# A change to a kernel

A Trainium2 kernel in raw Bass. Each change is traced through the code before it is run; then its result is given, and at the end why.

## The inputs

From the reference program:

~~~python
D_MODEL = 1024
BATCH = 1
SEQ = 256
DEPTH = 1
ATTN_HEADS = 8
HEAD_DIM = 64
ATTN_WIDTH = ATTN_HEADS * HEAD_DIM
Q_BLOCK = 128
POOL_WINDOWS = (2, 4, 8, 16)
POOL_GROUPS = len(POOL_WINDOWS)
POOL_WIDTH = D_MODEL - ATTN_WIDTH
POOL_GROUP_DIM = POOL_WIDTH // POOL_GROUPS
IN_WIDTH = 3 * ATTN_WIDTH + ATTN_HEADS + POOL_WIDTH
N_EXPERT_GROUPS = 4
EXPERTS_PER_GROUP = 8
TOP_K_EXPERT = 2
D_EXPERT = 256
N_MOD = 6
EPS = 1e-6
NEG_INF = -1e30
FGATE_BIAS_INIT = 3.0
CHUNK = 64
SB_HEADS = 8
SB_HEAD_DIM = 64
SB_WIDTH = SB_HEADS * SB_HEAD_DIM
HG_HEADS = 4
HG_HEAD_DIM = 128
HG_WIDTH = HG_HEADS * HG_HEAD_DIM
N_BRANCH = 2
D_FF = 4 * D_MODEL
IN_COLS = 3 * SB_WIDTH + 4 * HG_WIDTH + N_BRANCH * D_MODEL
_drawn_inputs = setup_inputs
def setup_inputs(seed=0):
    out = dict(first_inputs(seed))
    for name, value in second_inputs(seed + 1).items():
        if name != "x":
            out[name + "_2"] = value
    return out
def setup_inputs(seed=0):
    import zlib
    import numpy as np
    out = dict(_drawn_inputs(seed))
    spreads = {}
    factors = {'norm_mix_g': 6.121,
     'norm_ffn_g': 4.22,
     'b_fgate': 47.405,
     'b_router_group': 8.0,
     'b_router_expert': 8.0,
     'b_gate_2': 6.14,
     'lb_logits_2': 3.237,
     'hg_norm_g_2': 3.585}
    for name, (base, spread) in spreads.items():
        noise = np.random.default_rng([zlib.crc32(name.encode()), seed]).standard_normal(out[name].shape)
        drawn = base * np.exp(spread * noise) if base else spread * noise
        out[name] = __import__('jax').numpy.asarray(drawn.astype(out[name].dtype))
    for name, factor in factors.items():
        out[name] = (out[name] * factor).astype(out[name].dtype)
    return out
~~~

## The kernel

This version passes the check below. Parts that the changes do not touch are left out, as marked.

~~~python
import concourse.bass as bass
from concourse import mybir
from contextlib import ExitStack, contextmanager
import numpy as np
D = 1024
NE = 32
LIM = 32
# ... lines 8 to 18 stand in the diff
    t = {}
    t["ident"] = (p == f)
# ... lines 21 to 25 left out
    t["negst"] = np.where(p < f, 0.0, -1e30)
    t["st01"] = (p < f)
# ... lines 28 to 33 stand in the diff
        h = 1 << l
        m.append((p // (2 * h) == f // (2 * h)) & (p % (2 * h) < h) & (f % (2 * h) >= h))
    t["hgm"] = np.concatenate(m, 1)
    t["reset"] = np.broadcast_to((np.arange(256) % 64 != 0), (128, 256))
    return np.ascontiguousarray(np.concatenate([np.asarray(t[n], np.float32) for n, _ in CONSTS], 1))
# ... lines 39 to 56 left out
    def last(self):
        return self.sem, self.n
class Uncounted:
    def then_inc(self, sem, n):
        return self
# ... lines 62 to 75 left out
def flat(x):
    return x.rearrange("p a b -> p (a b)")
def build(nc, a, out):
# ... lines 79 to 81 left out
    with root:
        def tensors(ctx):
            return lambda name, shape, dt=fp: ctx.enter_context(nc.sbuf_tensor(name, shape, dt))
# ... lines 85 to 89 left out
        raw = [sb(f"raw{i}", [128, 2048]) for i in range(NR)]
        halves = ExitStack()
        whi = [tensors(halves)(f"whi{i}", [128, 2048], fr) for i in range(NS)]
        wlo = [tensors(halves)(f"wlo{i}", [128, 2048], fr) for i in range(NS)]
        halves.close()
        raw += [sb(f"raw{NR + i}", [128, 2048]) for i in range(2 * NS)]
        cst = sb("cst", [128, NCONST])
        C, o_ = {}, 0
# ... lines 98 to 100 left out
        X = sb("X", [128, 2, 1024])
        GT = sb("GT", [128, 2048])
        GTM, GTF = GT[:, 0:1024], GT[:, 1024:2048]
        both = ExitStack()
        XH = tensors(both)("XH", [128, 8, 256], fr)
        XL = tensors(both)("XL", [128, 8, 256], fr)
# ... lines 107 to 111 left out
        XT = sb("XT", [128, 8, 256])
        cc = sb("cc", [128, 8])
        ce = sb("ce", [128, 8])
        cact = sb("cact", [128, 8])
        gcol = sb("gcol", [128, 4, 8])
        badc = sb("badc", [128, 48])
        mcol = sb("mcol", [128, 5, 8])
        acol = sb("acol", [128, 2, 8])
# ... lines 120 to 126 left out
        p1 = ExitStack()
# ... lines 128 to 142 stand in the diff
        lf = t1("lf", [128, 2, 8])
        lt = t1("lt", [128, 2, 8])
# ... lines 145 to 147 left out
        SEL = t1("SEL", [16, 8], fr)
        one = t1("one", [128, 128], fr)
# ... lines 150 to 156 stand in the diff
        p2 = ExitStack()
        t2 = tensors(p2)
# ... lines 159 to 237 left out
        w_in, w_out = a["w_in_t"], a["w_out_t"]
        pieces = []
        def ada(b, k):
# ... lines 241 to 251 stand in the diff
            if y < NE // 4:
                pieces += [("exp", a["w_exp"], 4 * y + s, k) for k in range(2) for s in range(4)]
            if y:
                pieces += [("exp", a["w_exp"], 4 * y - 4 + s, 2) for s in range(4)]
        E1 = len(pieces)
# ... lines 257 to 270 left out
        split_no = {}
# ... lines 272 to 285 stand in the diff
            in_slot[k] = i
# ... lines 287 to 293 stand in the diff
        raw_landed = [sem(f"raw_landed{i}") for i in range(len(ring))]
        small = {n: sem(f"ld_{n}") for n in ("c", "first", "cst", "later", "badc", "g", "x", "wf", "bfg", "bands", "pw", "psc", "gtf",
# ... lines 296 to 300 left out
        def counter(name):
            steps.append(Steps(sem(name)))
# ... lines 303 to 309 stand in the diff
        x_pe, x_act, x_dve = counter("x_pe"), counter("x_act"), counter("x_dve")
# ... lines 311 to 313 left out
        def at(name):
            if counting[0]:
                return Steps.count.get(name, (hi_made.sem, 1))
            return Steps.count[name]
        def landed(i):
            return raw_landed[slot[i]], 16 * use[i]
        def loaded(name):
            return small[name], 16
        cur = {}
        bank_of, holder = {}, {}
        class Banks:
            def __init__(self, ids):
                self.ids, self.k = ids, 0
            def take(self, e, name):
                k = self.ids[self.k % len(self.ids)]
                self.k += 1
                if k in holder:
                    e.wait_ge(*at(("read", holder[k])))
                holder[k] = name
                bank_of[name] = k
                return ps[k]
        def bank(name):
            return ps[bank_of.get(name, 0)]
        def mm(e, o, l, r, start, stop):
            return e.matmul(o, l, r, start=start, stop=stop, skip_group_check=True)
        def mm3(e, o, l, r, start, stop):
            mm(e, o, l[0], r[0], start, False)
            mm(e, o, l[0], r[1], False, False)
            return mm(e, o, l[1], r[0], False, stop)
# ... lines 343 to 348 left out
        def sp_load(e, upto):
            while cur["sp"] < min(upto, NP):
# ... lines 351 to 353 left out
                r = ring[slot[i]]
# ... lines 355 to 361 stand in the diff
                    e.dma_start(r, w[b, k, :, :]).then_inc(raw_landed[slot[i]], 16)
        def sp_small(e, name, dst, src):
            e.dma_start(dst, src).then_inc(small[name], 16)
        def act_pieces(e, upto):
            while cur["act"] < upto:
# ... lines 367 to 370 left out
                if kind == "w":
                    j = split_no[i]
                    e.wait_ge(*landed(i))
                    if E1 <= i < E1 + NS:
# ... lines 375 to 394 stand in the diff
                cur["pool"] += 1
# ... lines 396 to 400 left out
        def dve_pieces(e, upto):
            while cur["dve"] < upto:
                i = cur["dve"]
                cur["dve"] += 1
                kind, w, b, k = pieces[i]
# ... lines 406 to 411 stand in the diff
            if b >= 10:
                d = GTF[:, 512 * (b % 2):512 * (b % 2) + 512]
                e.wait_ge(*loaded("gtf"))
                e.tensor_tensor(d, d, p[:, :], ALU.add).then_inc(*mix_dve(("read", ("ada", b)), ("mod", b)))
            else:
                d = mcol[:, b // 2, 4 * (b % 2):4 * (b % 2) + 4]
                e.wait_ge(*loaded("badc"))
                e.tensor_tensor(d, p[:, 0:4], badc[:, 4 * b:4 * b + 4], ALU.add).then_inc(
                    *mix_dve(("read", ("ada", b)), ("mod", b)))
        def pe_rows(e, banks, b, k):
            i = ai[(b, k)]
            p = banks.take(e, ("ada_rows", b)) if k == 0 else bank(("ada_rows", b))
            e.wait_ge(*at("crep"))
            e.wait_ge(*landed(i))
# ... lines 426 to 442 stand in the diff
            e.wait_ge(*steps_.last())
            e.activation(rs[:, t:t + 1], ss[:, t:t + 1], ACT.Ln, bias=C["eps"], scale=1.0 / D).then_inc(*steps_())
            e.wait_ge(*steps_.last())
# ... lines 446 to 448 left out
            e.tensor_scalar(dst[:, t, :], X[:, t, :], rs[:, t:t + 1], None, ALU.mult).then_inc(*steps_((name, "xn", t)))
        def pe_turn(e, banks, src, q, steps_, name):
            p = banks.take(e, (name, q))
            for c in (2 * q, 2 * q + 1):
                for t in range(2):
                    if c == 0 and name != "x0":
                        e.wait_ge(*at((name, "xn", t)))
                    i = turn(e, p[:, 256 * (c % 2) + 128 * t:256 * (c % 2) + 128 * t + 128], src[:, t, 128 * c:128 * c + 128])
            i.then_inc(*steps_((name, "turned", q)))
        def dve_columns(e, acols, bcols, steps_, name, parts=True):
# ... lines 459 to 472 left out
        def dve_low(e, q, steps_, name):
            sl = slice(2 * q, 2 * q + 2)
            e.wait_ge(*at((name, "H", q)))
            e.tensor_tensor(XL[:, sl, :], XT[:, sl, :], XH[:, sl, :], ALU.subtract).then_inc(*steps_((name, "ready", q)))
        def act_high(e, steps_, name, qs=range(4)):
            for q in qs:
# ... lines 479 to 509 stand in the diff
                for n in (2 * q, 2 * q + 1):
# ... lines 511 to 522 left out
        def token_major(e, banks, j, xname, steps_, name, between=None):
# ... lines 524 to 537 left out
        def act_copy(e, dst, scale, steps_, name):
            for q in range(2):
                e.wait_ge(*at((name, "mm", q)))
                e.activation(flat(dst[:, 2 * q:2 * q + 2, :]), bank((name, q))[:, :], ACT.Copy, scale=scale).then_inc(
                    *steps_(("read", (name, q)), (name, "out", q)))
# ... lines 543 to 545 left out
        def sp_mixer(e):
            sp_small(e, "c", cc[:, :], a["c_t"])
            sp_small(e, "x", X[:, :, :], a["x"][0].rearrange("(t p) d -> p t d", p=128))
# ... lines 549 to 567 stand in the diff
            e.activation(ce[:, :], cc[:, :], ACT.Exp, scale=-1.0).then_inc(*mix_act("ce"))
            for t in range(2):
# ... lines 570 to 609 stand in the diff
            act_heads(e, 0)
# ... lines 611 to 623 left out
            for g in range(2, 4):
# ... lines 625 to 630 stand in the diff
            e.wait_ge(*at(("mx", h)))
            if h >= 4:
                e.wait_ge(*at(("p_turned", h - 4)))
            for t, n, o in ((0, 128, 0), (1, 256, 128)):
                e.activation(Sp[h % 4][:, o:o + n], p[:, o:o + n], ACT.Exp, bias=mxs[:, h, t:t + 1], scale=-1.0,
                             accum_out=sms[:, h, t:t + 1]).then_inc(*mix_act(*[("soft", h), ("read", ("sc", h))] if t else []))
        def act_xt(e, qs):
# ... lines 638 to 644 stand in the diff
            e.wait_ge(*at(("band", g)))
            e.activation(dT[:, g, :], bank(("band", g))[:, 0:256], ACT.Copy).then_inc(*mix_act(("read", ("band", g)), ("dT", g)))
# ... lines 647 to 655 left out
        def dve_mixer(e):
# ... lines 657 to 662 left out
            e.tensor_tensor(cact[:, :], cc[:, :], ce[:, :], ALU.mult).then_inc(*mix_dve("cact"))
            e.wait_ge(*mix_dve.last())
            e.tensor_copy(crep[:, :, :], cact[:, :].rearrange("p (a b) -> p a b", b=1).broadcast_to([128, 8, 32])).then_inc(
                *mix_dve("crep"))
# ... lines 667 to 707 stand in the diff
            e.tensor_copy(FR[:, 128:384], p[0:16, 0:256]).then_inc(*mix_dve(("read", "frow"), "FR"))
# ... lines 709 to 711 left out
            dve_scale_probs(e, 0)
# ... lines 713 to 730 stand in the diff
            dve_scale_probs(e, 6)
            dve_scale_probs(e, 7)
            dve_cat(e, 1)
            dve_ada(e, 6)
            dve_probs(e, 4)
            dve_probs(e, 5)
            dve_ada(e, 7)
            dve_cat(e, 2)
            for g in range(2):
# ... lines 740 to 747 stand in the diff
            e.wait_ge(*mix_dve.last())
            e.scalar_tensor_tensor(out=AF, in0=mcol[:, 4, :], scalar=1.0, in1=gcol[:, 1, :], op0=ALU.add, op1=ALU.mult).then_inc(
# ... lines 750 to 756 left out
            for n in range(8):
                e.wait_ge(*at(("mix_sum", n)))
                e.wait_ge(*at(("x0", "T", n // 2)))
# ... lines 760 to 782 stand in the diff
            e.tensor_reduce(mxs[:, h, 0:1], p[:, 0:128], AX.X, ALU.min).then_inc(*mix_dve())
            e.tensor_reduce(mxs[:, h, 1:2], p[:, 128:384], AX.X, ALU.min).then_inc(*mix_dve(("mx", h)))
# ... lines 785 to 800 left out
        def dve_pooled(e, g):
# ... lines 802 to 805 left out
            e.wait_ge(*at(("catH", 4 + g)))
# ... lines 807 to 843 stand in the diff
                    mm(e, o, C["ones"], lf[:, 0, :], True, False)
# ... lines 845 to 877 stand in the diff
            pe_values(e, rest, 1)
            pe_ada(e, rest, 6)
            pe_band(e, rest, 0)
# ... lines 881 to 895 left out
            pe_values(e, rest, 3)
# ... lines 897 to 911 stand in the diff
                    for c in range(4):
                        pe_logits(e, c)
                if n == 7:
# ... lines 915 to 930 stand in the diff
        def pe_scores(e, banks, n):
            p = [banks.take(e, ("sc", 2 * n + r)) for r in range(2)]
            if n == 0:
# ... lines 934 to 937 left out
                e.wait_ge(*at("SEL"))
# ... lines 939 to 944 stand in the diff
                    rows_ = slice(64 * r, 64 * r + 64)
# ... lines 946 to 977 left out
        def pe_mix_part(e, n, kb):
# ... lines 979 to 992 left out
        def pe_back(e, n):
            e.wait_ge(*at(("x1", n)))
            for t in range(2):
                k = 4 + 2 * t + n // 4
                if n % 4 == 0:
                    if k in holder:
                        e.wait_ge(*at(("read", holder[k])))
                    holder[k] = ("acc", t)
                i = mm(e, ps[k][:, 128 * (n % 4):128 * (n % 4) + 128], XT[:, n, 128 * t:128 * t + 128], C["ident"], n % 4 == 0, False)
            i.then_inc(*mix_pe(("back", n)))
# ... lines 1003 to 1014 left out
        xi = {(pieces[i][2], pieces[i][3]): i for i in range(E0, E1)}
# ... lines 1016 to 1022 stand in the diff
        def act_moe(e):
# ... lines 1024 to 1033 left out
            for t in range(2):
# ... lines 1035 to 1042 stand in the diff
            e.activation(r2[4][:, :], r2[4][:, :], ACT.Exp).then_inc(*moe_act("ev_exp"))
# ... lines 1044 to 1158 left out
            e.tensor_copy(CN[:, :], p[:, 64:96]).then_inc(*step(("read", "rank")))
# ... lines 1160 to 1203 left out
        def pe_moe(e, banks):
# ... lines 1205 to 1210 left out
            mm(e, p[:, 64:96], C["ones"], MK[:, 1, :], False, True).then_inc(*moe_pe("ranked"))
# ... lines 1212 to 1220 stand in the diff
                    p = pe_gate_up(e, ub.take(e, ("gu", y)), y, 0)
# ... lines 1222 to 1668 left out
            e.tensor_scalar(NON, C["ones"], -1.0, None, ALU.mult).then_inc(*hyb_dve("non"))
# ... lines 1670 to 2001 left out
def kernel(**inputs):
# ... lines 2003 to 2006 left out
    def chunked(w):
        return w.reshape(w.shape[0] // 128, 128, w.shape[1]).transpose(1, 0, 2)
# ... lines 2009 to 2014 left out
    w_in = x["w_in"][0]
# ... lines 2016 to 2019 left out
    data = {
# ... lines 2021 to 2026 left out
# ... lines 2027 to 2035 stand in the diff
        "w_router": chunked(_np.concatenate([x["w_router_group"][0],
# ... lines 2037 to 2061 left out
~~~

## The check

Each version is built for the chip and then run in the instruction-level simulator with its race detector on. The run must end, and the outputs must be finite and agree with the reference within bounds. A version can fail by a data race, a semaphore race, a deadlock, NaN or inf, wrong values, a read of memory that it has not written, or a refusal by the build. The simulator fills memory that was never written with NaN and refuses most reads of bytes that still belong to an earlier tile.

## Change 1, to the kernel above

~~~diff
--- before.py
+++ after.py
@@ -8,11 +8,11 @@
 MORE = 64
 NR = 5
 NS = 4
-CONSTS = [("ident", 128), ("o32", 128), ("eps", 1), ("su", 128), ("ones", 128), ("neg", 256), ("maskA", 8),
+CONSTS = [("ident", 128), ("o32", 128), ("eps", 1), ("su", 128), ("ones", 128), ("neg", 256), ("maskA", 8), ("sel8", 8),
           ("iota1", 64), ("desc", 8), ("ui", 128), ("negst", 128), ("hgm", 1024), ("reset", 256), ("st01", 128)]
 NCONST = sum(n for _, n in CONSTS)
 NFIRST = 257
-NSOON = NFIRST + 520
+NSOON = NFIRST + 528
 def const_table():
     p = np.arange(128)[:, None]
     f = np.arange(128)[None, :]
@@ -28,6 +28,7 @@
     t["iota1"] = np.broadcast_to(np.arange(1, 65), (128, 64))
     t["desc"] = np.broadcast_to(np.arange(8, 0, -1), (128, 8))
     t["maskA"] = (p % 8 == np.arange(8)[None, :]) & (p < 16)
+    t["sel8"] = (p % 32 == np.arange(8)[None, :])
     t["eps"] = np.full((128, 1), 1e-6)
     m = [p == f]
     for l in range(7):
@@ -128,15 +129,22 @@
         t1 = tensors(p1)
         xn = t1("xn", [128, 2, 1024])
         bfg = t1("bfg", [128, 8])
-        wf = t1("wf", [128, 8, 8])
+        wf = t1("wf", [128, 8, 32])
         psc = t1("psc", [128, 4])
         crep = t1("crep", [128, 8, 32])
+        sooner = [ExitStack() for _ in range(3)]
+        early = [tensors(sooner[0])("early0", [128, 2048])]
+        sooner[0].close()
         qT = t1("qT", [128, 4, 256])
         kT = t1("kT", [128, 4, 256])
         vt = t1("vt", [128, 2, 512])
         ut = xn[:, 1, :].rearrange("p (a b) -> p a b", a=2)
+        early.append(tensors(sooner[1])("early1", [128, 2048]))
+        sooner[1].close()
         bands = t1("bands", [128, 4, 384])
         pw = t1("pw", [128, 4, 128])
+        early.append(tensors(sooner[2])("early2", [128, 2048]))
+        sooner[2].close()
         dT = t1("dT", [128, 4, 256])
         Sp = [t1(f"Sp{i}", [128, 384]) for i in range(4)]
         pT = [t1(f"pT{i}", [128, 384]) for i in range(2)] + [xn[:, 0, 384 * i:384 * i + 384] for i in range(2)]
@@ -150,7 +158,7 @@
         late = t1("late", [128, 384], fr)
         mxs = t1("mxs", [128, 8, 2])
         sms = t1("sms", [128, 8, 2])
-        acc = [t1(f"acc{i}", [128, 512]) for i in range(2)] + [flat(XT[:, 2 * i:2 * i + 2, :]) for i in range(2)]
+        acc = [t1(f"acc{i}", [128, 512]) for i in range(2)]
         p1.close()
         WR, WS = [GTM[:, 288 * i:288 * i + 288].rearrange("p (a b) -> p a b", a=8) for i in range(2)]
         RB, RS = GTM[:, 576:612], GTM[:, 612:648]
@@ -241,11 +249,14 @@
             return "ada", a["w_ada"], b, k
         def dense(w, b, k):
             return "w", w, b, k
-        pieces += [ada(0, 0), ada(0, 1), ada(2, 0), dense(w_in, 0, 0), ada(2, 1), dense(w_in, 1, 0), dense(w_in, 2, 0)]
-        pieces += [ada(1, 0), ada(1, 1), ada(3, 0), dense(w_in, 0, 1), ada(3, 1), dense(w_in, 1, 1)]
-        pieces += [dense(w_in, 2, 1), ada(4, 0), dense(w_in, 3, 0), ada(4, 1), dense(w_in, 3, 1), ada(5, 0), ada(5, 1)]
+        def quarter(v, f):
+            return "quarter", a["w_ada_q"], v, f
+        pieces += [quarter(0, 0), quarter(1, 0)] + [dense(w_in, b, 0) for b in range(3)]
+        pieces += [quarter(v, f) for f in (1, 2) for v in range(2)] + [dense(w_in, 0, 1), quarter(0, 3), quarter(1, 3)]
+        pieces += [dense(w_in, 1, 1), dense(w_in, 2, 1), ada(4, 0), dense(w_in, 3, 0), ada(4, 1), dense(w_in, 3, 1), ada(5, 0), ada(5, 1)]
         pieces += [dense(w_out, 0, 1), ada(6, 0), dense(w_out, 1, 1), ada(6, 1), ada(7, 0), ada(7, 1), ada(8, 0), ada(8, 1)]
         pieces += [dense(w_out, 0, 0), ada(9, 0), dense(w_out, 1, 0), ada(9, 1)] + [ada(b, k) for b in (10, 11) for k in range(2)]
+        qi = {(pieces[i][2], pieces[i][3]): i for i in range(len(pieces)) if pieces[i][0] == "quarter"}
         ai = {(pieces[i][2], pieces[i][3]): i for i in range(len(pieces)) if pieces[i][0] == "ada"}
         E0 = len(pieces)
         for y in range(NE // 4 + 1):
@@ -272,14 +283,21 @@
         for i in range(NP):
             if pieces[i][0] == "w":
                 split_no[i] = len(split_no)
-        ring = [r[:, :] for r in raw]
-        turns = [(E0 + k) % NR for k in range(NR)] + [NR + k + NS * h for k in range(NS) for h in range(2)] + [13, 14]
+        ring = [r[:, :] for r in raw] + [GT[:, :]] + [x[:, :] for x in early] + [flat(X[:, :, :])]
+        fixed = {qi[(0, 1)]: 15, qi[(1, 1)]: 16, qi[(0, 2)]: 17, qi[(1, 2)]: 18}
         slot, use, earlier, in_slot, last_exp = [], [], [], {}, {}
+        taken = 0
         for i in range(NP):
-            k = i % NR
+            if i == E0:
+                turns = [(taken + k) % NR for k in range(NR)] + [19] + [NR + k + NS * h for k in range(NS) for h in range(2)] + [13, 14]
             if pieces[i][0] == "exp":
-                k = turns[(i - E0) % 15 if i < E1 - 6 else i - E1 + 13]
+                k = turns[(i - E0) % 16]
                 last_exp[k] = i
+            elif i in fixed:
+                k = fixed[i]
+            else:
+                k = (taken if i < E0 else i) % NR
+                taken += 1
             earlier.append(in_slot.get(k))
             use.append(1 + slot.count(k))
             slot.append(k)
@@ -287,7 +305,7 @@
         def low_on_pool(i):
             j = split_no[i]
             if i < E0:
-                return j >= 8
+                return False
             if i < E1 + 20:
                 return i in (E1, E1 + 1, E1 + 4)
             return j % 3 == 0
@@ -303,7 +321,7 @@
             return steps[-1]
         hi_made = counter("hi_made")
         lo_dve, lo_pool = counter("lo_dve"), counter("lo_pool")
-        ada_pe, ada_act = counter("ada_pe"), counter("ada_act")
+        ada_pe, ada_act, ada_dve = counter("ada_pe"), counter("ada_act"), counter("ada_dve")
         mix_pe, mix_act, mix_dve = counter("mix_pe"), counter("mix_act"), counter("mix_dve")
         moe_pe, moe_act, moe_dve = counter("moe_pe"), counter("moe_act"), counter("moe_dve")
         rt_dve = counter("rt_dve")
@@ -355,7 +373,9 @@
                 if earlier[i] is not None:
                     e.wait_ge(*at(("freed", earlier[i])))
                 if kind == "exp":
-                    if slot[i] >= NR:
+                    if slot[i] == 19:
+                        e.wait_ge(*at(("x0", "turned", 3)))
+                    elif slot[i] >= NR:
                         e.wait_ge(*at(("wread", 8 + (slot[i] - NR) % NS if slot[i] < NR + 2 * NS else 11)))
                     e.dma_start(r, w[b, :, 2048 * k:2048 * k + 2048]).then_inc(raw_landed[slot[i]], 16)
                 else:
@@ -375,20 +395,28 @@
                         e.wait_ge(*at(("freed", last_exp[NR + j % NS])))
                     elif j >= NS:
                         e.wait_ge(*at(("wread", j - NS)))
-                    e.activation(whi[j % NS][:, :], r, ACT.Copy).then_inc(*hi_made(("hi", j)))
+                    for x in ([slice(0, 1024), slice(1024, 2048)] if j < 3 else [slice(0, 2048)]):
+                        e.activation(whi[j % NS][:, x], r[:, x], ACT.Copy).then_inc(*hi_made(("hi", j), ("hi", j, x.start // 1024)))
+        def act_quarter(e, f):
+            for v in range(2):
+                e.wait_ge(*at(("quarter", v, f)))
+                if f >= 2:
+                    e.wait_ge(*at(("quarter_read", f - 2)))
+                e.activation(acc[v][:, 256 * (f % 2):256 * (f % 2) + 256], bank(("quarter", v, f))[:, 0:256], ACT.Copy).then_inc(
+                    *ada_act(("read", ("quarter", v, f)), ("quarter_out", v, f)))
         def act_ada(e, b):
-            s = acc[b // 2 % 2 if b < 4 else b % 2 + 2 * (b >= 10)]
             e.wait_ge(*at(("ada_rows", b)))
-            if b not in (0, 2):
-                e.wait_ge(*at(("accread", b - 1 if b < 4 else (1, 3)[b % 2] if b < 6 else b - 2)))
-            e.activation(s[:, :], bank(("ada_rows", b))[:, :], ACT.Copy).then_inc(*ada_act(("read", ("ada_rows", b)), ("acc", b)))
+            e.wait_ge(*at(("accread", b - 2)))
+            e.activation(acc[b % 2][:, :], bank(("ada_rows", b))[:, :], ACT.Copy).then_inc(
+                *ada_act(("read", ("ada_rows", b)), ("acc", b)))
         def low_part(e, i, steps_):
             j = split_no[i]
-            e.wait_ge(*at(("hi", j)))
             if E1 <= i < E1 + NS:
                 e.wait_ge(*at(("freed", last_exp[NR + NS + j % NS])))
-            e.tensor_tensor(wlo[j % NS][:, :], ring[slot[i]], whi[j % NS][:, :], ALU.subtract).then_inc(
-                *steps_(("lo", j), ("freed", i)))
+            for x in ([slice(0, 1024), slice(1024, 2048)] if i < E0 else [slice(0, 2048)]):
+                e.wait_ge(*at(("hi", j, x.start // 1024) if j < 3 else ("hi", j)))
+                e.tensor_tensor(wlo[j % NS][:, x], ring[slot[i]][:, x], whi[j % NS][:, x], ALU.subtract).then_inc(
+                    *steps_(("lo", j, x.start // 1024), *[("lo", j), ("freed", i)] if x.stop == 2048 else []))
         def pool_pieces(e, upto):
             while cur["pool"] < upto:
                 i = cur["pool"]
@@ -406,6 +434,39 @@
                 r = ring[slot[i]]
                 if kind == "w" and not low_on_pool(i):
                     low_part(e, i, lo_dve)
+        def dve_products(e, b, k):
+            s, i = acc[b % 2], ai[(b, k)]
+            r = ring[slot[i]]
+            if k == 0:
+                e.wait_ge(*at(("quarter_read", 3)))
+            e.wait_ge(*landed(i))
+            for c in range(4):
+                x, m = r[:, 512 * c:512 * c + 512], cact[:, 4 * k + c:4 * k + c + 1]
+                if k + c == 0:
+                    x = e.tensor_scalar(s[:, :], x, m, None, ALU.mult)
+                else:
+                    e.wait_ge(*ada_dve.last())
+                    x = e.scalar_tensor_tensor(out=s[:, :], in0=x, scalar=m, in1=s[:, :], op0=ALU.mult, op1=ALU.add)
+                x.then_inc(*ada_dve(*[("freed", i)] if c == 3 else [], *[("acc", b)] if c == 3 and k else []))
+        def dve_quarter(e, f):
+            e.wait_ge(*at(("quarter_sum", f)))
+            e.wait_ge(*loaded("badc"))
+            e.tensor_tensor(mcol[:, 0:2, 2 * f:2 * f + 2], bank(("quarter_sum", f))[:, 0:4].rearrange("p (v c) -> p v c", v=2),
+                            badc[:, 0:16].rearrange("p (v c) -> p v c", v=2)[:, :, 2 * f:2 * f + 2], ALU.add).then_inc(
+                *mix_dve(("read", ("quarter_sum", f))))
+            s = slice(2 * f, 2 * f + 2)
+            e.wait_ge(*mix_dve.last())
+            e.wait_ge(*loaded("g"))
+            e.scalar_tensor_tensor(out=acol[:, 0, s], in0=mcol[:, 1, s], scalar=1.0, in1=gcol[:, 0, s],
+                                   op0=ALU.add, op1=ALU.mult).then_inc(*mix_dve())
+            e.wait_ge(*mix_dve.last())
+            if f == 0:
+                e.wait_ge(*at(("n1", "turned", 0)))
+            for c in (2 * f, 2 * f + 1):
+                src = XT[:, c, :] if f else bank(("n1", 0))[:, 256 * c:256 * c + 256]
+                e.tensor_scalar(XT[:, c, :], src, acol[:, 0, c:c + 1], mcol[:, 0, c:c + 1], ALU.mult, ALU.add).then_inc(
+                    *mix_dve(*[("n1", "T", f)] if c % 2 else [], *[("read", ("n1", 0))] if c == 1 else []))
+            dve_low(e, f, mix_dve, "n1")
         def dve_ada(e, b):
             p = bank(("ada", b))
             e.wait_ge(*at(("ada_sum", b)))
@@ -426,17 +487,36 @@
             for c in range(4):
                 x = mm(e, p[32 * c:32 * c + 32, :], crep[:, 4 * k + c, :], ring[slot[i]][:, 512 * c:512 * c + 512], k == 0, k == 1)
             x.then_inc(*ada_pe(("freed", i), *[("ada_rows", b)] if k else []))
+        def pe_quarter(e, banks, f):
+            for v in range(2):
+                i = qi[(v, f)]
+                p = banks.take(e, ("quarter", v, f))
+                e.wait_ge(*at("crep"))
+                e.wait_ge(*landed(i))
+                for c in range(8):
+                    x = mm(e, p[32 * (c % 4):32 * (c % 4) + 32, 0:256], crep[:, c, :], ring[slot[i]][:, 256 * c:256 * c + 256],
+                           c < 4, c >= 4)
+                x.then_inc(*ada_pe(("freed", i), ("quarter", v, f)))
+        def pe_quarter_sum(e, banks, f):
+            p = banks.take(e, ("quarter_sum", f))
+            e.wait_ge(*loaded("first"))
+            for v in range(2):
+                e.wait_ge(*at(("quarter_out", v, f)))
+                for q in range(2):
+                    o = 256 * (f % 2) + 128 * q
+                    x = mm(e, p[:, 2 * v + q:2 * v + q + 1], acc[v][:, o:o + 128], C["o32"][:, 0:1], v + q == 0, v + q == 2)
+            x.then_inc(*mix_pe(("quarter_sum", f), ("quarter_read", f)))
         def pe_ada(e, banks, b):
-            s = acc[b // 2 % 2 if b < 4 else b % 2 + 2 * (b >= 10)]
+            s, one_ = acc[b % 2], C["ones" if b < 6 else "o32"]
             p = banks.take(e, ("ada", b))
             e.wait_ge(*at(("acc", b)))
-            e.wait_ge(*loaded("first"))
+            e.wait_ge(*loaded("cst"))
             if b >= 10:
-                mm(e, p[:, :], C["o32"], s[:, :], True, True).then_inc(*mix_pe(("ada_sum", b), ("accread", b)))
+                mm(e, p[:, :], one_, s[:, :], True, True).then_inc(*mix_pe(("ada_sum", b), ("accread", b)))
             else:
                 for q in range(3):
-                    mm(e, p[:, q:q + 1], s[:, 128 * q:128 * q + 128], C["o32"][:, 0:1], q == 0, False)
-                mm(e, p[:, 3:4], s[:, 384:512], C["o32"][:, 0:1], False, True).then_inc(*mix_pe(("ada_sum", b), ("accread", b)))
+                    mm(e, p[:, q:q + 1], s[:, 128 * q:128 * q + 128], one_[:, 0:1], q == 0, False)
+                mm(e, p[:, 3:4], s[:, 384:512], one_[:, 0:1], False, True).then_inc(*mix_pe(("ada_sum", b), ("accread", b)))
         def act_stat(e, t, ready, steps_, name):
             e.wait_ge(*ready)
             e.activation(flat(XT[:, 4 * t:4 * t + 4, :]), X[:, t, :], ACT.Square, accum_out=ss[:, t:t + 1]).then_inc(*steps_())
@@ -479,31 +559,29 @@
                 sl = slice(2 * q, 2 * q + 2)
                 e.wait_ge(*at((name, "T", q)))
                 e.activation(XH[:, sl, :], XT[:, sl, :], ACT.Copy).then_inc(*steps_((name, "H", q)))
-        def feature_half(e, banks, j, half, name):
+        def feature_part(e, banks, j, cs, name):
             h, l = whi[j % NS], wlo[j % NS]
             for q in range(2):
-                p = bank((name, q)) if half else banks.take(e, (name, q))
+                p = bank((name, q)) if cs[0] else banks.take(e, (name, q))
                 for n in (2 * q, 2 * q + 1):
-                    for c in range(4):
+                    for c in cs:
                         if n == 0:
-                            e.wait_ge(*at(("n1", "ready", 2 * half + c // 2)))
-                            e.wait_ge(*at(("lo", j)))
-                        w = slice(512 * c + 128 * n, 512 * c + 128 * n + 128)
-                        i = mm3(e, p[:, 256 * (n % 2):256 * (n % 2) + 256], (h[:, w], l[:, w]),
-                                (XH[:, 4 * half + c, :], XL[:, 4 * half + c, :]), half == 0 and n % 2 == 0 and c == 0,
-                                half == 1 and c == 3)
-                i.then_inc(*mix_pe(*[(name, "mm", q)] if half else [], *[("wread", j)] if q else []))
-        def token_half(e, banks, j, half, name, t):
+                            e.wait_ge(*at(("n1", "ready", c // 2)))
+                            e.wait_ge(*at(("lo", j, c % 4 // 2)))
+                        w = slice(512 * (c % 4) + 128 * n, 512 * (c % 4) + 128 * n + 128)
+                        i = mm3(e, p[:, 256 * (n % 2):256 * (n % 2) + 256], (h[:, w], l[:, w]), (XH[:, c, :], XL[:, c, :]),
+                                c == 0 and n % 2 == 0, c == 7)
+                i.then_inc(*mix_pe(*[(name, "mm", q)] if c == 7 else [], *[("wread", j)] if q and c % 4 == 3 else []))
+        def token_part(e, banks, j, cs, name, t):
             h, l = whi[j % NS], wlo[j % NS]
-            p = bank((name, t)) if half else banks.take(e, (name, t))
+            p = bank((name, t)) if cs[0] else banks.take(e, (name, t))
             x = slice(128 * t, 128 * t + 128)
-            e.wait_ge(*at(("lo", j)))
-            for c in range(4):
-                e.wait_ge(*at(("n1", "ready", 2 * half + c // 2)))
-                w = slice(512 * c, 512 * c + 512)
-                i = mm3(e, p[:, :], (XH[:, 4 * half + c, x], XL[:, 4 * half + c, x]), (h[:, w], l[:, w]),
-                        half == 0 and c == 0, half == 1 and c == 3)
-            i.then_inc(*mix_pe(*[(name, "mm", t)] if half else [], *[("wread", j)] if t else []))
+            for c in cs:
+                e.wait_ge(*at(("n1", "ready", c // 2)))
+                e.wait_ge(*at(("lo", j, c % 4 // 2)))
+                w = slice(512 * (c % 4), 512 * (c % 4) + 512)
+                i = mm3(e, p[:, :], (XH[:, c, x], XL[:, c, x]), (h[:, w], l[:, w]), c == 0, c == 7)
+            i.then_inc(*mix_pe(*[(name, "mm", t)] if c == 7 else [], *[("wread", j)] if t and c % 4 == 3 else []))
         def feature_major(e, banks, j, xname, steps_, name, between=None):
             for q in range(2):
                 p = banks.take(e, (name, q))
@@ -549,19 +627,22 @@
             sp_small(e, "first", cst[:, 0:NFIRST], a["consts"][:, 0:NFIRST])
             sp_small(e, "badc", badc[:, :], a["b_ada_cols"])
             sp_small(e, "g", gcol[:, :, :], a["g_cols"])
-            sp_load(e, 7)
+            sp_load(e, 5)
             sp_small(e, "wf", wf[:, :, :], a["w_f"])
             sp_small(e, "bfg", bfg[:, :], a["b_fgate"][0:1, :].broadcast_to([128, 8]))
             sp_small(e, "cst", cst[:, NFIRST:NSOON], a["consts"][:, NFIRST:NSOON])
-            sp_load(e, 18)
+            sp_load(e, 16)
+            e.wait_ge(*at(("freed", qi[(0, 2)])))
             sp_small(e, "bands", bands[:, :, :].rearrange("p a b -> p (a b)"), a["bands"])
             sp_small(e, "pw", pw[:, :, :], a["w_pool_t"])
             sp_small(e, "psc", psc[:, :], a["pool_scale_cols"])
+            sp_load(e, 24)
             sp_small(e, "later", cst[:, NSOON:], a["consts"][:, NSOON:])
+            e.wait_ge(*at(("freed", qi[(0, 1)])))
             sp_small(e, "wr", WR, a["w_router"])
             sp_small(e, "rb", RB, a["b_router"][0:1, :].broadcast_to([128, 36]))
             sp_small(e, "gtf", GTF, a["b_ada"][0:1, 5120:6144].broadcast_to([128, 1024]))
-            sp_load(e, E0 + NR)
+            sp_load(e, E0 + 6)
         def act_mixer(e):
             e.preload_act_table_set("natural_log_exp_and_others")
             e.wait_ge(*loaded("c"))
@@ -570,40 +651,44 @@
                 if t == 0:
                     e.wait_ge(*loaded("first"))
                 act_stat(e, t, loaded("x"), mix_act, "n1")
-            act_ada(e, 0)
-            act_pieces(e, 4)
-            act_ada(e, 2)
-            act_high(e, mix_act, "n1", (0, 1))
-            act_pieces(e, 7)
-            act_ada(e, 1)
-            act_pieces(e, 11)
-            act_ada(e, 3)
-            act_high(e, mix_act, "n1", (2, 3))
+            act_quarter(e, 0)
+            act_pieces(e, 3)
+            act_high(e, mix_act, "n1", (0,))
+            act_pieces(e, 5)
+            act_quarter(e, 1)
+            act_high(e, mix_act, "n1", (1,))
+            act_quarter(e, 2)
+            act_pieces(e, 10)
+            act_high(e, mix_act, "n1", (2,))
+            act_quarter(e, 3)
+            act_pieces(e, 13)
+            act_high(e, mix_act, "n1", (3,))
+            act_pieces(e, 14)
+            e.wait_ge(*at("flog_parts"))
+            e.activation(dT[:, 0, :], bank("flog_parts")[:, 0:256], ACT.Copy).then_inc(*mix_act(("read", "flog_parts"), "flog_out"))
+            act_copy(e, qT, -0.125, mix_act, "q")
             act_pieces(e, 16)
-            act_copy(e, qT, -0.125, mix_act, "q")
             e.wait_ge(*at("lt"))
             e.activation(lf[:, :, :], lt[:, :, :], ACT.Abs).then_inc(*mix_act())
             e.wait_ge(*mix_act.last())
             e.activation(lf[:, :, :], lf[:, :, :], ACT.Exp, scale=-1.0).then_inc(*mix_act())
             e.wait_ge(*mix_act.last())
             e.activation(lf[:, :, :], lf[:, :, :], ACT.Ln, bias=1.0).then_inc(*mix_act("lf_log"))
+            act_copy(e, kT, 1.0, mix_act, "k")
             act_pieces(e, 18)
-            act_copy(e, kT, 1.0, mix_act, "k")
-            act_ada(e, 4)
-            act_pieces(e, 21)
             act_rows(e, vt, 0, mix_act, "v")
-            act_ada(e, 5)
             act_soft(e, 0)
             act_soft(e, 1)
             act_rows(e, vt, 1, mix_act, "v")
+            act_pieces(e, 21)
             act_soft(e, 2)
             act_soft(e, 3)
-            act_pieces(e, 23)
             act_ada(e, 6)
             act_rows(e, ut, 0, mix_act, "u")
             act_soft(e, 4)
             act_soft(e, 5)
             act_xt(e, (0, 1))
+            act_pieces(e, 23)
             act_ada(e, 7)
             act_xt(e, (2, 3))
             act_rows(e, ut, 1, mix_act, "u")
@@ -625,6 +710,8 @@
                 act_pooled(e, g)
             act_pieces(e, 31)
             act_heads(e, 3)
+            act_ada(e, 10)
+            act_ada(e, 11)
             act_pieces(e, E0)
         def act_soft(e, h):
             p = bank(("sc", h))
@@ -638,7 +725,8 @@
             for q in qs:
                 e.wait_ge(*at(("x0", "turned", q)))
                 if q == 0:
-                    e.wait_ge(*at("flog_sum"))
+                    e.wait_ge(*at("flog_parts"))
+                    e.wait_ge(*at(("n1", "ready", 3)))
                 e.activation(flat(XT[:, 2 * q:2 * q + 2, :]), bank(("x0", q))[:, :], ACT.Copy).then_inc(
                     *mix_act(("read", ("x0", q)), ("x0", "T", q)))
         def act_band(e, g):
@@ -667,41 +755,39 @@
             e.wait_ge(*loaded("x"))
             for t in range(2):
                 dve_scale(e, t, xn, mix_dve, "n1")
-            for q in (2, 3):
+            dve_quarter(e, 0)
+            dve_pieces(e, 3)
+            for q in range(1, 4):
                 e.wait_ge(*at(("n1", "turned", q)))
                 e.tensor_copy(flat(XT[:, 2 * q:2 * q + 2, :]), bank(("n1", q))[:, :]).then_inc(*mix_dve(("read", ("n1", q))))
-            dve_ada(e, 0)
-            dve_pieces(e, 4)
-            dve_ada(e, 2)
-            dve_half(e, 0)
-            dve_pieces(e, 7)
-            e.wait_ge(*loaded("first"))
+            dve_pieces(e, 5)
             e.tensor_copy(one[:, :], C["ident"]).then_inc(*mix_dve())
+            dve_quarter(e, 1)
             e.wait_ge(*loaded("cst"))
             e.tensor_scalar(late[:, 0:128], C["neg"][:, 128:256], -1.0, None, ALU.mult).then_inc(*mix_dve())
             e.tensor_scalar(late[:, 128:384], C["neg"], -1.0, None, ALU.mult).then_inc(*mix_dve("late"))
-            dve_ada(e, 1)
-            dve_pieces(e, 11)
-            dve_ada(e, 3)
-            dve_half(e, 1)
+            e.tensor_copy(SEL[:, :], C["maskA"][0:16, :]).then_inc(*mix_dve("SEL"))
+            dve_quarter(e, 2)
+            dve_pieces(e, 10)
+            dve_quarter(e, 3)
             dve_pieces(e, 14)
+            dve_products(e, 4, 0)
             p = bank("flog")
             e.wait_ge(*at("flog_sum"))
             e.wait_ge(*loaded("bfg"))
             e.tensor_tensor(lt[:, :, :], p[:, 0:16].rearrange("p (a b) -> p a b", a=2), row2(bfg[:, :]), ALU.add).then_inc(
                 *mix_dve(("read", "flog"), "lt"))
-            e.wait_ge(*at(("n1", "H", 3)))
-            e.tensor_copy(SEL[:, :], C["maskA"][0:16, :]).then_inc(*mix_dve("SEL"))
+            dve_pieces(e, 16)
             e.wait_ge(*at("lf_log"))
             e.scalar_tensor_tensor(out=lf[:, :, :], in0=lt[:, :, :], scalar=0.0, in1=lf[:, :, :],
                                    op0=ALU.min, op1=ALU.subtract).then_inc(*mix_dve("lf"))
-            dve_pieces(e, 17)
             pf = bank("cum")[:, 0:16].rearrange("p (a b) -> p a b", a=2)
             e.wait_ge(*at("cum_sum"))
             e.tensor_copy(Fh[:, :, :], pf).then_inc(*mix_dve())
             e.wait_ge(*mix_dve.last())
             e.tensor_copy(FF[:, :, 0:8], Fh[:, :, :]).then_inc(*mix_dve())
             e.tensor_tensor(FF[:, :, 8:16], pf, Fh[:, :, :], ALU.subtract).then_inc(*mix_dve(("read", "cum"), "FF"))
+            dve_products(e, 4, 1)
             p = bank("frow")
             e.wait_ge(*at("f_turned"))
             e.tensor_copy(FR[:, 0:128], p[0:16, 0:128]).then_inc(*mix_dve())
@@ -713,18 +799,22 @@
             dve_scale_probs(e, 1)
             dve_scores(e, 2)
             dve_scores(e, 3)
-            dve_ada(e, 4)
+            dve_products(e, 5, 0)
             dve_probs(e, 0)
             dve_probs(e, 1)
             dve_scale_probs(e, 2)
             dve_scale_probs(e, 3)
+            dve_products(e, 5, 1)
+            dve_pieces(e, 21)
             dve_scores(e, 4)
             dve_scores(e, 5)
-            dve_ada(e, 5)
+            dve_ada(e, 4)
             dve_probs(e, 2)
             dve_probs(e, 3)
+            dve_ada(e, 5)
             dve_scale_probs(e, 4)
             dve_scale_probs(e, 5)
+            dve_pieces(e, 23)
             dve_scores(e, 6)
             dve_scores(e, 7)
             dve_cat(e, 0)
@@ -740,8 +830,10 @@
                 dve_pooled(e, g)
             dve_probs(e, 6)
             dve_probs(e, 7)
+            dve_pieces(e, 29)
             for g in range(2, 4):
                 dve_pooled(e, g)
+            dve_pieces(e, 31)
             dve_cat(e, 3)
             dve_ada(e, 8)
             dve_ada(e, 9)
@@ -760,23 +852,6 @@
                 e.scalar_tensor_tensor(out=XT[:, n, :], in0=ps[n % 4][:, 256 * (n // 4):256 * (n // 4) + 256],
                                        scalar=mcol[:, 2, n:n + 1], in1=XT[:, n, :], op0=ALU.mult, op1=ALU.add).then_inc(
                     *mix_dve(("x1", n), ("read", ("x1", n))))
-        def dve_half(e, half):
-            s = slice(4 * half, 4 * half + 4)
-            e.wait_ge(*at(("mod", half)))
-            e.wait_ge(*at(("mod", 2 + half)))
-            e.wait_ge(*loaded("g"))
-            e.scalar_tensor_tensor(out=acol[:, 0, s], in0=mcol[:, 1, s], scalar=1.0, in1=gcol[:, 0, s],
-                                   op0=ALU.add, op1=ALU.mult).then_inc(*mix_dve())
-            e.wait_ge(*mix_dve.last())
-            for q in (2 * half, 2 * half + 1):
-                if not half:
-                    e.wait_ge(*at(("n1", "turned", q)))
-                for c in (2 * q, 2 * q + 1):
-                    src = XT[:, c, :] if half else bank(("n1", q))[:, 256 * (c % 2):256 * (c % 2) + 256]
-                    e.tensor_scalar(XT[:, c, :], src, acol[:, 0, c:c + 1], mcol[:, 0, c:c + 1], ALU.mult, ALU.add).then_inc(
-                        *mix_dve(*[("n1", "T", q)] if c % 2 else [], *[("read", ("n1", q))] if c % 2 and not half else []))
-            for q in (2 * half, 2 * half + 1):
-                dve_low(e, q, mix_dve, "n1")
         def dve_scores(e, h):
             p = bank(("sc", h))
             e.wait_ge(*at(("scored", h // 2)))
@@ -807,37 +882,44 @@
             e.tensor_tensor(XL[:, 4 + g, :], dT[:, g, :], XH[:, 4 + g, :], ALU.subtract).then_inc(*mix_dve(("cat", 4 + g)))
         def pe_mixer(e):
             qb, kb, vb, ab = Banks([0, 1]), Banks([2, 3]), Banks([4, 5]), Banks([6, 7])
-            pe_rows(e, ab, 0, 0)
+            pe_quarter(e, ab, 0)
             e.wait_ge(*loaded("first"))
-            for q in range(4):
-                pe_turn(e, vb if q < 2 else kb, xn, q, mix_pe, "n1")
-            pe_rows(e, ab, 0, 1)
-            pe_rows(e, ab, 2, 0)
-            pe_ada(e, qb, 0)
-            pe_rows(e, ab, 2, 1)
-            pe_ada(e, qb, 2)
-            feature_half(e, qb, 0, 0, "q")
-            feature_half(e, kb, 1, 0, "k")
-            pe_rows(e, ab, 1, 0)
-            pe_rows(e, ab, 1, 1)
-            token_half(e, vb, 2, 0, "v", 0)
-            pe_rows(e, ab, 3, 0)
-            pe_ada(e, ab, 1)
-            pe_rows(e, ab, 3, 1)
-            token_half(e, vb, 2, 0, "v", 1)
-            pe_ada(e, ab, 3)
-            feature_half(e, qb, 3, 1, "q")
+            pe_turn(e, vb, xn, 0, mix_pe, "n1")
+            pe_quarter_sum(e, ab, 0)
+            pe_turn(e, vb, xn, 1, mix_pe, "n1")
+            for q in (2, 3):
+                pe_turn(e, kb, xn, q, mix_pe, "n1")
+            feature_part(e, qb, 0, (0, 1), "q")
+            feature_part(e, kb, 1, (0, 1), "k")
+            pe_quarter(e, ab, 1)
+            token_part(e, vb, 2, (0, 1), "v", 0)
+            pe_quarter_sum(e, ab, 1)
+            token_part(e, vb, 2, (0, 1), "v", 1)
+            pe_quarter(e, ab, 2)
+            feature_part(e, qb, 0, (2, 3), "q")
+            pe_quarter_sum(e, ab, 2)
+            feature_part(e, kb, 1, (2, 3), "k")
+            pe_quarter(e, ab, 3)
+            token_part(e, vb, 2, (2, 3), "v", 0)
+            pe_quarter_sum(e, ab, 3)
+            token_part(e, vb, 2, (2, 3), "v", 1)
+            feature_part(e, qb, 3, (4, 5), "q")
+            feature_part(e, qb, 3, (6, 7), "q")
+            p = ab.take(e, "flog_parts")
+            e.wait_ge(*loaded("wf"))
+            for c in range(8):
+                i = mm(e, p[32 * (c % 4):32 * (c % 4) + 32, 0:256], wf[:, c, :], XT[:, c, :], c < 4, c >= 4)
+            i.then_inc(*mix_pe("flog_parts"))
+            feature_part(e, kb, 4, (4, 5, 6, 7), "k")
             p = ab.take(e, "flog")
-            e.wait_ge(*loaded("wf"))
-            for t in range(2):
-                for c in range(8):
-                    i = mm(e, p[:, 8 * t:8 * t + 8], XT[:, c, 128 * t:128 * t + 128], wf[:, c, :], c == 0, c == 7)
+            e.wait_ge(*at("flog_out"))
+            e.wait_ge(*loaded("cst"))
+            for t in range(2):
+                i = mm(e, p[:, 8 * t:8 * t + 8], dT[:, 0, 128 * t:128 * t + 128], C["sel8"], t == 0, t == 1)
             i.then_inc(*mix_pe("flog_sum"))
-            feature_half(e, kb, 4, 1, "k")
-            pe_block(e, ab, 4)
+            token_part(e, vb, 5, (4, 5, 6, 7), "v", 0)
             p = ab.take(e, "cum")
             e.wait_ge(*at("lf"))
-            e.wait_ge(*loaded("cst"))
             for t in range(2):
                 o = p[:, 8 * t:8 * t + 8]
                 if t:
@@ -845,33 +927,31 @@
                 mm(e, o, C["su"], lf[:, t, :], not t, False)
                 i = mm(e, o, C["ident"], lf[:, t, :], False, True)
             i.then_inc(*mix_pe("cum_sum"))
-            token_half(e, vb, 5, 1, "v", 0)
+            token_part(e, vb, 5, (4, 5, 6, 7), "v", 1)
             p = ab.take(e, "frow")
             e.wait_ge(*at("FF"))
             for t in range(2):
                 i = turn(e, p[0:16, 128 * t:128 * t + 128], FF[:, t, :])
             i.then_inc(*mix_pe("f_turned"))
-            pe_block(e, ab, 5)
+            token_part(e, ab, 6, (0, 1, 2, 3), "u", 0)
             pe_scores(e, qb, 0)
-            token_half(e, vb, 5, 1, "v", 1)
             pe_scores(e, kb, 1)
-            pe_ada(e, ab, 4)
-            token_half(e, ab, 6, 0, "u", 0)
+            token_part(e, ab, 7, (4, 5, 6, 7), "u", 0)
             pe_probs(e, vb, 0)
             pe_probs(e, vb, 1)
+            pe_scores(e, qb, 2)
             pe_block(e, vb, 6)
-            token_half(e, ab, 7, 1, "u", 0)
-            pe_scores(e, qb, 2)
-            pe_ada(e, vb, 5)
+            token_part(e, ab, 6, (0, 1, 2, 3), "u", 1)
+            pe_ada(e, vb, 4)
             pe_turn(e, vb, X, 0, mix_pe, "x0")
             pe_turn(e, vb, X, 1, mix_pe, "x0")
-            token_half(e, ab, 6, 0, "u", 1)
             pe_probs(e, vb, 2)
             pe_probs(e, vb, 3)
+            pe_ada(e, vb, 5)
             pe_block(e, vb, 7)
             pe_turn(e, vb, X, 2, mix_pe, "x0")
             pe_turn(e, vb, X, 3, mix_pe, "x0")
-            token_half(e, ab, 7, 1, "u", 1)
+            token_part(e, ab, 7, (4, 5, 6, 7), "u", 1)
             pe_scores(e, kb, 3)
             rest = Banks([4, 5, 6, 7])
             pe_values(e, rest, 0)
@@ -897,15 +977,17 @@
             pe_ada(e, rest, 8)
             for n in range(4):
                 pe_mix_part(e, n, 1)
+            pe_block(e, rest, 10)
             pe_ada(e, rest, 9)
-            for n in range(4, 8):
-                pe_mix_part(e, n, 1)
             p = rest.take(e, "shift")
             e.wait_ge(*at(("mod", 7)))
             e.wait_ge(*loaded("wr"))
             for c in range(8):
                 i = mm(e, p[:, 0:36], BF[:, c:c + 1].broadcast_to([128, 128]), WR[:, c, :], c == 0, c == 7)
             i.then_inc(*mix_pe("shifted"))
+            for n in range(4, 8):
+                pe_mix_part(e, n, 1)
+            pe_block(e, rest, 11)
             for n in range(8):
                 pe_mix_part(e, n, 0)
                 if n == 6:
@@ -915,16 +997,15 @@
                     pe_logits(e, 4)
                 if n >= 2:
                     pe_back(e, n - 2)
+            pe_back(e, 6)
             pe_logits(e, 5)
+            pe_back(e, 7)
             pe_logits(e, 6)
-            pe_back(e, 6)
-            pe_back(e, 7)
             pe_logits(e, 7)
             for k in range(1, 4):
                 holder[k] = ("x1", 4 + k)
-            few = Banks([1, 2])
             for b in (10, 11):
-                pe_block(e, few, b)
+                pe_ada(e, Banks([b - 9]), b)
         def pe_block(e, banks, b):
             for k in range(2):
                 pe_rows(e, banks, b, k)
@@ -939,6 +1020,7 @@
                 e.wait_ge(*at("FR"))
             for r in range(2):
                 mm(e, p[r][:, 0:384], one[:, :], late[:, :], True, False)
+            for r in range(2):
                 mm(e, p[r][:, 0:384], SEL[:, 2 * n + r:2 * n + r + 1].broadcast_to([16, 128]), FR[:, :], False, False)
             for t, n_, o in ((0, 128, 0), (1, 256, 128)):
                 for r in range(2):
@@ -1016,7 +1098,7 @@
         def sp_moe(e):
             for n in X1:
                 e.wait_ge(*at(n))
-            sp_load(e, E0 + 15)
+            sp_load(e, E0 + 16)
             e.wait_ge(*at("mask"))
             sp_small(e, "fin", GTM, a["norm_final_g"].rearrange("(a n) -> a n", a=1).broadcast_to([128, 1024]))
             sp_load(e, E1 + NR)
@@ -1035,8 +1117,6 @@
                 for h in range(2):
                     e.activation(XNH[:, t, 512 * h:512 * h + 512], ps[4 + 2 * t + h][:, :], ACT.Copy, scale=rs[:, t:t + 1]).then_inc(
                         *moe_act(("xnh", 2 * t + h)))
-            act_ada(e, 10)
-            act_ada(e, 11)
             e.wait_ge(*at("lg_less"))
             e.activation(r4[1][:, :, :], r4[1][:, :, :], ACT.Exp).then_inc(*moe_act("lg_exp"))
             e.wait_ge(*at("ev_diff"))
@@ -1212,9 +1292,6 @@
             gb, ub, db, tb = Banks([0, 2]), Banks([1]), Banks([2, 0]), Banks([3])
             for q in range(4):
                 pe_gather(e, gb, 0, q)
-                if q == 1:
-                    pe_ada(e, Banks([3]), 10)
-                    pe_ada(e, Banks([1]), 11)
             gb = db
             for y in range(NQ + 1):
                 if y < NQ:
@@ -2027,9 +2104,10 @@
         "b_ada_cols": cols(x["b_ada"][0]),
         "b_ada": x["b_ada"],
         "b_fgate": x["b_fgate"],
-        "w_f": chunked(w_in[:, 1536:1544]),
+        "w_f": chunked(_np.pad(w_in[:, 1536:1544], ((0, 0), (0, 24)))),
         "pool_scale_cols": cols(x["pool_scale"][0]),
         "w_pool_t": x["w_pool"][0].transpose(1, 0, 2),
+        "w_ada_q": x["w_ada"][0][:, 0:2048].reshape(8, 128, 2, 4, 256).transpose(2, 3, 1, 0, 4).reshape(2, 4, 128, 2048),
         "w_ada": blocked(x["w_ada"][0]),
         "w_in_t": blocked(_np.concatenate([w_in[:, 0:1536], w_in[:, 1544:2056]], 1)),
         "w_out_t": blocked(x["w_out"][0]),
~~~

### Trace

1. Hunks in order.
 - CONSTS gains `sel8` (8 columns); NSOON becomes 257+528.
 - `wf` widens to [128,8,32]; `early0..2` overlay tiles of p1.
 - `acc` keeps two tiles.
 - Pieces: eight `quarter` pieces replace ada 0..3.
 - Ring: slots 15 (GT), 16..18 (early), 19 (X); expert turns 15→16; `low_on_pool` False below E0.
 - `ada_dve` counter; `hi`/`lo` in halves.
 - `dve_products`, `dve_quarter`, `pe_quarter`, `pe_quarter_sum`; `pe_ada` with `ones` for b<6.
 - `feature_part`/`token_part`; SP, ACT, DVE and PE orders rewritten; flog by parts through `dT`.
 - ada 10 and 11 move into the mixer; host adds `w_ada_q` and pads `w_f`.

2. Constants. su 128 + ones 128 + neg 256 + maskA 8 + sel8 8 = 528, so the "cst" load covers sel8, and PE waits `loaded("cst")` before using it.

3. Overlays. early0 is 2048 floats: qT 1024 + kT 1024. early1: bands 1536 + pw 512 = 2048. early2: dT 1024, Sp0, Sp1 and 256 floats of Sp2. Can a later tenant overwrite a quarter still being read? bands and pw wait `freed qi[(0,2)]`. WR, RB and GTF wait `freed qi[(0,1)]`. qT is written after `("q","mm",..)`, later on PE than quarter 1. dT is written after `flog_parts`, later than quarter 2. PE matmuls complete in program order, as the Trainium skill's TensorE page states, so those waits cover the reads.

4. Slots. Pieces 0..4 take 0..4; 5..8 take 15..18; 9..13 take 0..4; 14 (ada 4,0) slot 0; 15 (j6) slot 1; 17 (j7) slot 3; 20 (j8) slot 1; 35 slot 1. E0=36 and taken=32, so expert turns start at slots 2,3,4,0,1, then 19. The 96 expert pieces are six rounds of 16 turns: 5+1+8+2. Slot 19's first load waits `("x0","turned",3)`, after the X readers on the printed mixer path. Later X uses are left out.

5. Quarter arithmetic. `w_ada_q` axes after the transpose are v,f,p,c,n, matching `256*c`. `pe_quarter` writes four 32-row quadrants, c<4 starting and c>=4 accumulating, so all 128 rows read by ACT exist. Sum columns `2*v+q` match the rearranged output, and `badc[:,0:16]` is v*8+c. Only the first sum matmul starts; the other columns have cleared bits and overwrite. For acc reuse, f=2 waits `quarter_read` 0.

6. Banks 6/7 in the opening. quarter 0: 6,7; sum 0: 6; quarter 1: 7,6; sum 1: 7; quarter 2: 6,7; sum 2: 6; quarter 3: 7,6; sum 3: 7; flog_parts 6; flog 7; cum 6; frow 7. Quarter 1's second take needs sum 0 read by `dve_quarter(0)`, which needs `act_quarter(0)` and the turned bank. `dve_low(0)` needs H 0, which ACT issues after `act_pieces(3)`; no return edge to PE. Quarter 3 similarly needs `dve_quarter(2)`.

7. XT. f=0 writes columns 0,1 from PSUM; columns 2..7 are copied and later scaled in place after `mix_dve.last()`. `act_xt` waits both `flog_parts` and `("n1","ready",3)`, covering the PE and DVE readers.

8. Split weights. For j<3, each half of `low_part` waits its own `("hi",j,half)`; `freed` comes on the second half. For j4, ACT waits `wread` 0, set by `feature_part(qb, 0, (2, 3))`, so both whi and wlo are reusable. Registering `("hi",j)` twice relies on the Steps class, left out; nobody waits on that name for j<3.

9. `dve_products`. The first write of acc waits `quarter_read` 3; each later step waits `ada_dve.last()`. The 128 row sums remain per partition, so `ones` is right for b 4,5. ada 6 waits `accread` 4. All operands are SBUF fp32 of legal shape.

10. flog. wf padded to 32 columns fills 32 rows per quadrant; sel8 picks p%32 and sums the four quadrants to token × 8. The second t overwrites in columns whose bits the first matmul cleared. Correct.

11. Removed waits. `one` no longer waits "first" directly; DVE has by then waited `quarter_sum` 0, which PE issued after waiting "first". The removed H 3 wait before SEL guarded nothing visible: SEL reads only cst, which is waited for.

12. PE now issues `token_part(e, ab, 7, ...)` before `pe_probs(e, vb, 0)`. Does lo 7 come from `dve_pieces(e, 21)`, after `dve_probs(0)`? That would be a cycle. The printed `dve_pieces(e, 16)` stops at j6. But the old version also put j7 (piece 17) on DVE, and no printed old call passes 17. Since that version passed, a call covering it must be in the left-out DVE lines; the only gap in this part of the mixer is between FR and `dve_scale_probs(e, 0)`, before `dve_probs`. So the cycle does not close on printed lines.

13. Banks 4/5 afterwards, taking one bank per probs: probs 4,5; block 6: 4; ada 4: 5; x0 0: 4 (needs `act_ada(6)`, needs accread 4, already issued); x0 1: 5 (needs `dve_ada(4)`, after scores 4,5, whose PE part precedes); probs 2: 4 (needs act_xt). ada 5, block 7 and x0 2,3 follow with `dve_ada(5)` and `act_ada(7)`. `act_pieces(23)` needs wread 5, already given. Acyclic.

14. SP. Piece 23 waits freed 18 from `dve_products(5,0)`; 25 waits low j8 in `dve_pieces(21)`; 33 and 35 wait low j10 and j11, now in `dve_pieces` 29 and 31. j10's hi needs wread 6, from the u pass. The ACT call that first reaches piece 28 may lie in left-out lines.

15. Tail. Blocks 10 and 11 use rest banks; `pe_back` waits their reads, made by `act_ada` 10 and 11, which wait accread 8 and 9, both earlier on PE. Then ada 10 and 11 sit in banks 1 and 2 after x1 5 and 6 are read. `pe_gather` with [0,2] waits for ada 11's read by `dve_ada(11)`; its place in the DVE order is left out, so a cycle there cannot be shown.

16. Weighing. No printed line yields a certain failure. The riskiest access is DMA into qT/kT, bands/pw, dT/Sp, GT and X; the `freed` waits, PE order and `("x0","turned",3)` close those seen. Remaining risk is a deadlock around ada 11 or a left-out X reader. The forecast is that it passes.

Verdict before the run: it passes the check (chance of passing: 71 in 100).

### Result

The version passed the check. It also gave the right result on a Trainium2 chip.

## Why change 1 passed

A near version deadlocked:

~~~text
DeadlockException: Deadlock detected!
simulate(): machine quiescent with 29 timeline(s) still parked — deadlock:
  core 0 I-123: parked on SemWait { wait: SyncWait { sync_type: semaphore, id: 151, ant_name: Some("ada_pe"), wait_mode: sem_ge_imm, wait_value: Some(13), wait_reg: None }, receive_overhead_ns: 0 }
  core 0 I-1247: parked on SemWait { wait: SyncWait { sync_type: semaphore, id: 154, ant_name: Some("mix_pe"), wait_mode: sem_ge_imm, wait_value: Some(50), wait_reg: None }, receive_overhead_ns: 8 }
[cut]
~~~

From that version to this one:

~~~diff
--- before.py
+++ after.py
@@ -812,4 +812,5 @@
             dve_probs(e, 2)
             dve_probs(e, 3)
+            dve_ada(e, 5)
             dve_scale_probs(e, 4)
             dve_scale_probs(e, 5)
@@ -821,5 +822,4 @@
             dve_scale_probs(e, 7)
             dve_cat(e, 1)
-            dve_ada(e, 5)
             dve_ada(e, 6)
             dve_probs(e, 4)
@@ -948,4 +948,5 @@
             pe_probs(e, vb, 2)
             pe_probs(e, vb, 3)
+            pe_ada(e, vb, 5)
             pe_block(e, vb, 7)
             pe_turn(e, vb, X, 2, mix_pe, "x0")
@@ -954,5 +955,4 @@
             pe_scores(e, kb, 3)
             rest = Banks([4, 5, 6, 7])
-            pe_ada(e, rest, 5)
             pe_values(e, rest, 0)
             pe_values(e, rest, 1)
~~~

The PE order around modulation block 5 was the weak point. `act_ada(e, 7)` runs `e.wait_ge(*at(("accread", b - 2)))`, so it needs block 5's `accread`, which only `pe_ada(e, vb, 5)` signals. After `pe_block(e, vb, 7)`, two `x0` turns take from the two banks 4 and 5; one reuses the bank of `("ada_rows", 7)` and waits for `act_ada(e, 7)`. Issuing `pe_ada(e, vb, 5)` before the block keeps this acyclic.

The near version issued `pe_ada(e, rest, 5)` after `pe_scores(e, kb, 3)`. PE then waited for ACT, and ACT for a PE instruction behind it. The `mix_pe` 50 wait is likely that `accread`: printed increments give 50 if each `pe_probs` and each `pe_scores`, whose increments are left out, adds one. The `ada_pe` 13 wait is likely SP at piece 31: its slot 2 held ada(8,0), whose `freed` follows eight quarters and blocks 6 and 7 (8 + 4 + 1).

The DVE move belongs to the same repair: with ada 5 in bank 4, the next `x0` turn waits for `dve_ada(e, 5)`. Left behind `dve_scores(e, 6)`, which needs the scores PE issues later, it would close another cycle (not run).

The rule, from the code: a PE take must not wait on a read that needs a later PE signal.

The trace in hindsight. The forecast was right. Step 13 decided it, reaching the right banks and "Acyclic", but it closed the critical stretch with "follow with `dve_ada(5)` and `act_ada(7)`" and never named `accread` 5, the wait that the near version shows to matter.



Step 12 rested on a left-out DVE call for j7; step 13 assumed one bank per `pe_probs`. The pass settles for the simulator the doubts in steps 12, 14 and 15 about j7, piece 28 and `dve_ada(e, 11)`. The separate chip run gave the right result.

To carry over. When matmuls on a queue are reordered around shared staging buffers and rotating PSUM banks, follow each bank take to the evacuation that frees it, and that evacuation's buffer-reuse wait to its producer. Where the producer is on that same queue, it must come earlier there, and the evacuating engine must not first need later work from that queue.
